# A change to a kernel

A Trainium2 kernel in raw Bass. Each change is traced through the code before it is run; then its result is given, and at the end why.

## The inputs

From the reference program:

~~~python
D_MODEL = 1024
BATCH = 1
SEQ = 512
DEPTH = 1
N_META = 16
ATT_HEADS = 8
ATT_HEAD_DIM = D_MODEL // 16
ATT_WIDTH = ATT_HEADS * ATT_HEAD_DIM
KV_LATENT = D_MODEL // 8
IDX_HEADS = 4
IDX_DIM = D_MODEL // 16
TOPK_MAX = 256
Q_BLOCK = 128
ML_HEADS = 4
ML_V_DIM = D_MODEL // 8
ML_QK_DIM = ML_V_DIM // 2
ML_WIDTH = ML_HEADS * ML_V_DIM
ML_CHUNK = 64
CONV_WIDTH = 4
GATE_SOFTCAP = 15.0
M_INIT = -1e30
D_FF = ((8 * D_MODEL // 3 + 255) // 256) * 256
LN_EPS = 1e-5
IN_SIZES = (ATT_WIDTH, KV_LATENT, IDX_HEADS * IDX_DIM, IDX_DIM, IDX_HEADS,
            2 * ML_HEADS * ML_QK_DIM, ML_WIDTH, ML_WIDTH, ML_HEADS, ML_HEADS)
D_IN = sum(IN_SIZES)
kernel_name = "hymba_dsa_mlstm_macaron_deepnorm"
_drawn_inputs = setup_inputs
def setup_inputs(seed: int = 0) -> dict:
    key = jax.random.key(seed)
    ks = jax.random.split(key, 24)
    beta = (8 * DEPTH) ** -0.25
    f32 = jnp.float32
    def nrm(k, shape, scale):
        return jax.random.normal(k, shape, f32) * scale
    return {
        "x": nrm(ks[0], (BATCH, SEQ, D_MODEL), 1.0),
        "meta_tokens": nrm(ks[1], (N_META, D_MODEL), 1.0),
        "ln1_g": 1.0 + nrm(ks[2], (DEPTH, D_MODEL), 0.02),
        "ln1_b": nrm(ks[3], (DEPTH, D_MODEL), 0.02),
        "ffn1_w_gate": nrm(ks[4], (DEPTH, D_MODEL, D_FF), D_MODEL ** -0.5),
        "ffn1_w_up": nrm(ks[5], (DEPTH, D_MODEL, D_FF), D_MODEL ** -0.5),
        "ffn1_w_down": nrm(ks[6], (DEPTH, D_FF, D_MODEL), D_FF ** -0.5 * beta),
        "w_in": nrm(ks[7], (DEPTH, D_MODEL, D_IN), D_MODEL ** -0.5),
        "w_uk": nrm(ks[8], (DEPTH, ATT_HEADS, ATT_HEAD_DIM, KV_LATENT), ATT_HEAD_DIM ** -0.5),
        "w_uv": nrm(ks[9], (DEPTH, ATT_HEADS, KV_LATENT, ATT_HEAD_DIM), KV_LATENT ** -0.5),
        "kv_norm_g": 1.0 + nrm(ks[10], (DEPTH, KV_LATENT), 0.02),
        "conv_w": nrm(ks[11], (DEPTH, CONV_WIDTH, 2 * ML_HEADS * ML_QK_DIM), CONV_WIDTH ** -0.5),
        "b_igate": nrm(ks[12], (DEPTH, ML_HEADS), 0.1),
        "b_fgate": jnp.linspace(3.0, 6.0, ML_HEADS, dtype=f32)[None, :] + nrm(ks[13], (DEPTH, ML_HEADS), 0.1),
        "ml_norm_g": 1.0 + nrm(ks[14], (DEPTH, ML_WIDTH), 0.02),
        "w_out": nrm(ks[15], (DEPTH, D_MODEL, D_MODEL), D_MODEL ** -0.5 * beta),
        "ln2_g": 1.0 + nrm(ks[16], (DEPTH, D_MODEL), 0.02),
        "ln2_b": nrm(ks[17], (DEPTH, D_MODEL), 0.02),
        "ffn2_w_gate": nrm(ks[18], (DEPTH, D_MODEL, D_FF), D_MODEL ** -0.5),
        "ffn2_w_up": nrm(ks[19], (DEPTH, D_MODEL, D_FF), D_MODEL ** -0.5),
        "ffn2_w_down": nrm(ks[20], (DEPTH, D_FF, D_MODEL), D_FF ** -0.5 * beta),
        "ln3_g": 1.0 + nrm(ks[21], (DEPTH, D_MODEL), 0.02),
        "ln3_b": nrm(ks[22], (DEPTH, D_MODEL), 0.02),
    }
def setup_inputs(seed=0):
    import zlib
    import numpy as np
    out = dict(_drawn_inputs(seed))
    spreads = {}
    factors = {'kv_norm_g': 8.0,
     'b_igate': 64.0,
     'ml_norm_g': 44.838,
     'ln2_g': 2.832,
     'ln2_b': 2.835,
     'ln3_g': 7.568,
     'ln3_b': 7.78}
    for name, (base, spread) in spreads.items():
        noise = np.random.default_rng([zlib.crc32(name.encode()), seed]).standard_normal(out[name].shape)
        drawn = base * np.exp(spread * noise) if base else spread * noise
        out[name] = __import__('jax').numpy.asarray(drawn.astype(out[name].dtype))
    for name, factor in factors.items():
        out[name] = (out[name] * factor).astype(out[name].dtype)
    return out
~~~

## The kernel

This version passes the check below. Parts that the changes do not touch are left out, as marked.

~~~python
from contextlib import ExitStack
import numpy as np
import concourse.bass as bass
from concourse import mybir
F32 = mybir.dt.float32
F32R = mybir.dt.float32r
ALU = mybir.AluOpType
ACT = mybir.ActivationFunctionType
AX = mybir.AxisListType
P = 128
D = 1024
KT = D // P
N_META = 16
SEQ = 512
T = N_META + SEQ
# ... lines 16 to 18 left out
ATT_H, ATT_D, LAT = 8, 64, 128
IDX_H = 4
TOPK = min(256, SEQ // 4)
ML_H, ML_DV = 4, 128
# ... lines 23 to 29 left out
START = [0] + [N_META + P * j for j in range(4)]
ROWS = [N_META] + [P] * 4
NT = len(START)
END = [s + r for s, r in zip(START, ROWS)]
# ... lines 34 to 47 left out
GROUPS = 2 * (NT - 1)
VW = ML_DV + 2
# ... lines 50 to 57 left out
X_LOADS = ((0, 1), (1, 2), (2, 4), (4, 6), (6, 8))
# ... lines 59 to 64 left out
HID0 = {0: 0, 2: FT}
GATE0 = {0: 0, 2: 2}
QUAD0 = {0: 0, 2: 2 * (PAIRS - 1)}
BW = 4 * P
# ... lines 69 to 74 stand in the diff
        def sb(name, shape, dt=F32, scope=ctx):
            return scope.enter_context(nc.sbuf_tensor(name, shape, dt))
        def sem(name):
            return ctx.enter_context(nc.semaphore(name))
        ps = ctx.enter_context(nc.psum_tensor("ps", [P, 8, 512], F32))
# ... lines 80 to 85 left out
        sil = sb("sil", [P, 2, T])
        ht = sb("ht", [P, 2, T])
        ident = sb("ident", [P, P])
# ... lines 89 to 91 left out
        def cols(v, p):
            return halves(v) if p == 0 else v[:, N_META:T]
        def flat(v, p):
            return v if p == 0 else v[:, N_META:T]
        def bank(b, p):
            return pair(b) if p == 0 else ps[:, b, :]
        def moving(v, p):
            if p == 0:
                return [(e, HT, v[:, e * HT:(e + 1) * HT]) for e in range(2)]
            return [(0, SEQ, v[:, N_META:T])]
        def halves(v):
            return v.rearrange("p (b n) -> p b n", b=2)
        def part(v, p, e):
            return v[:, e * HT:(e + 1) * HT] if p == 0 else v[:, N_META + e * HALF_SEQ:N_META + (e + 1) * HALF_SEQ]
        def part_bank(b, p, e):
            return ps[:, b + e, 0:(HT, HALF_SEQ)[p]]
        def parts(v, p):
            return halves(v) if p == 0 else halves(v[:, N_META:T])
        def part_banks(b, p):
            return ps[:, b:b + 2, 0:(HT, HALF_SEQ)[p]]
        split_scope = ExitStack()
        xh = sb("xh", [P, KT, T], F32R, split_scope)
        xl = sb("xl", [P, KT, T], F32R, split_scope)
        with ExitStack() as s:
            hh = sb("hh", [P, FT, T], F32R, s)
            hl = sb("hl", [P, FT, T], F32R, s)
        with ExitStack() as s:
# ... lines 119 to 121 left out
            hraw = sb("hraw", [P, FT, T], F32, s)
        with ExitStack() as s:
            qi = sb("qi", [P, 4, T], F32, s)
# ... lines 125 to 136 stand in the diff
            kvg = sb("kvg", [P, LAT], F32, s)
            bg = sb("bg", [P, 8], F32, s)
            wi = sb("wi", [P, NT, IDX_H], F32, s)
            gates = sb("gates", [P, NT, 36], F32, s)
            parted = sb("parted", [36, 2, T], F32R, s)
            picks = sb("picks", [36, 6 * P], F32R, s)
            tok = sb("tok", [P, NT, 12], F32, s)
            top8 = sb("top8", [P, 2, 8], F32, s)
            keep8 = sb("keep8", [P, 2, 8], F32, s)
            crms = sb("crms", [P, 2, NT], F32, s)
            smax = sb("smax", [P, NT, ATT_H], F32, s)
            nmax = sb("nmax", [P, NT, ATT_H], F32, s)
            rsum = sb("rsum", [P, NT, ATT_H], F32, s)
            rinv = sb("rinv", [P, NT, ATT_H], F32, s)
            bst = sb("bst", [P, ML_H * 4, 6], F32, s)
            mv = sb("mv", [P, ML_H * 4, 2], F32, s)
            mls = sb("mls", [P, 3, ML_H * 4], F32, s)
# ... lines 154 to 158 left out
        def token_block(v, k0, p, e):
            return v[:, k0:k0 + 4, e * HT:(e + 1) * HT] if p == 0 else \
                v[:, k0:k0 + 4, N_META + e * HALF_SEQ:N_META + (e + 1) * HALF_SEQ]
# ... lines 162 to 181 left out
        with ExitStack() as s:
            zrow = sb("zrow", [P, 4, D], F32, s)
            gb = sb("gb", [P, 2, D], F32, s)
        bst3 = sil[:, 0, 0:4 * KT * 6].rearrange("p (j n) -> p j n", j=4)
        mv3 = sil[:, 0, 192:200].rearrange("p (j n) -> p j n", j=4)
        sd3, rstd3 = sil[:, 0, 200:204], sil[:, 0, 204:208]
        SC_OFF = [None] + [sum(END[1:j]) for j in range(1, NT)]
# ... lines 189 to 191 left out
        for G in range(GROUPS):
# ... lines 193 to 197 left out
        st = wt_flat[:, 6 * P + 4 * SEQ:6 * P + 4 * SEQ + 8 * VW].rearrange("p (j c v) -> p j c v", j=4, c=2)
        qi_flat = qi[:, :, :].rearrange("p c t -> p (c t)")
        wts = qi_flat[:, 0:4 * SEQ].rearrange("p (j g q) -> p j g q", j=4, g=ML_H)
        place = (0, 2, 1, 3)
        kw = sil[:, :, :].rearrange("p e t -> p (e t)")[:, 0:1024].rearrange("p (i f) -> p i f", i=4)
        e_arg = sil[0:4, 0, :]
        up = upad[:, :].rearrange("p (c t) -> p c t", c=4)
# ... lines 205 to 211 stand in the diff
        ig_row, lf_row = ht[0:4, 0, :], ht[0:4, 1, :]
        def yml(h):
            return (ht if h < 2 else rows)[:, h % 2, N_META:T]
# ... lines 215 to 217 left out
        cmat = cs[:, :, 0:LAT]
        ki2 = sc[:, 0:NT * P].rearrange("p (j c) -> p j c", j=NT)
# ... lines 220 to 261 left out
        mask_ready = sem("mask_ready")
# ... lines 263 to 268 left out
        ct_turned = sem("ct_turned")
# ... lines 270 to 308 left out
        ql_ready = sem("ql_ready")
        ql_own = sem("ql_own")
        s_done = sem("s_done")
        s_masked = sem("s_masked")
# ... lines 313 to 320 stand in the diff
        y_ready = sem("y_ready")
        yt_turned = sem("yt_turned")
        ya_hi = sem("ya_hi")
        ya_lo = sem("ya_lo")
# ... lines 325 to 362 left out
        def _(sp):
            def load_x(i):
                k0, k1 = X_LOADS[i]
                sp.dma_start(x[:, k0:k1, :], a["x"][:, k0:k1, :]).then_inc(x_in[i], 16)
# ... lines 367 to 388 left out
            def load_gate_up(p, s, f, u):
                slot_free(u, False)
                for m, w in enumerate((a[f"ffn{p // 2 + 1}_w_gate"], a[f"ffn{p // 2 + 1}_w_up"])):
# ... lines 392 to 431 left out
            def load_mixer_params():
# ... lines 433 to 435 left out
                sp.dma_start(kvg[:, :], a["kv_norm_g"].broadcast_to([P, LAT])).then_inc(par_in, 16)
# ... lines 437 to 450 left out
        def _(pool):
            n_pl = [0]
            def link(ins):
                n_pl[0] += 1
                ins.then_inc(pl, 1)
                pool.wait_ge(pl, n_pl[0])
# ... lines 457 to 461 left out
            def x_lo(k, hi_sem, n, done, p):
                pool.wait_ge(hi_sem, n)
                pool.tensor_tensor(flat(xl[:, k, :], p), flat(x[:, k, :], p), flat(xh[:, k, :], p).bitcast(F32), ALU.subtract)\
                    .then_inc(done, 1)
            def sums(p):
# ... lines 467 to 469 left out
                else:
                    pool.wait_ge(nm_spread, ML_H)
                    pool.wait_ge(tok_turned, 1)
                    pool.wait_ge(yml_lo, ML_H)
# ... lines 474 to 477 left out
                def add(m, sq_slot, n):
# ... lines 479 to 481 left out
                    pool.tensor_tensor(ss, ss, flat(sil[:, sq_slot, :], p), ALU.add).then_inc(s["sums_done"], 1)
# ... lines 483 to 495 left out
            def mix_lo(n):
                u = MIX0 + n
                pool.wait_ge(w_hi, u + 1)
                pool.tensor_tensor(wlo[:, u % 2, :], wraw[:, u % 2, :], whi[:, u % 2, :].bitcast(F32), ALU.subtract)\
                    .then_inc(w_lo, 1)
            def mixer():
# ... lines 502 to 515 left out
                pool.memset(v1[:, :, :, ML_DV:VW], 1.0).then_inc(pad_ready, 1)
# ... lines 517 to 524 left out
                for j in range(1, NT):
                    pool.wait_ge(acc_done, 4 * j)
                    d = sc[:, SC_OFF[j] + START[j]:SC_OFF[j] + END[j]]
                    pool.affine_select(out=d, in_=d, compare_op=ALU.is_ge, fill=-MASKED if j == 1 else MASKED, base=0,
                                       pattern=[[-1, P]], channel_multiplier=1).then_inc(idx_masked, 1)
                def causal_mask(j):
                    pool.wait_ge(bias_ready, j)
                    d = sc[:, SC_OFF[j] + START[j]:SC_OFF[j] + END[j]]
                    pool.affine_select(out=d, in_=d, compare_op=ALU.is_ge, fill=UNPICKED, base=0,
                                       pattern=[[-1, P]], channel_multiplier=1).then_inc(mask_ready, 1)
                def decay_mask(h):
                    pool.wait_ge(exp_done, h + 1)
# ... lines 537 to 542 stand in the diff
                    pool.tensor_tensor(parted[32:36, i, N_META:T], row[:, N_META:T], parted[0:4, i, N_META:T].bitcast(F32),
                                       ALU.subtract).then_inc(parted_lo, 1)
                    pool.wait_ge(parted_lo, i + 1)
                pool.wait_ge(w_lo, MIX0 + 5)
# ... lines 547 to 551 left out
                decay_mask(0)
                decay_mask(1)
                causal_mask(2)
                mix_lo(8)
# ... lines 556 to 561 stand in the diff
                    pool.wait_ge(yml_hi, h + 1)
                    pool.tensor_tensor(xl[:, 4 + h, N_META:T], yml(h), xh[:, 4 + h, N_META:T].bitcast(F32),
                                       ALU.subtract)\
                        .then_inc(yml_lo, 1)
                causal_mask(NT - 1)
# ... lines 567 to 572 left out
            for n, q in enumerate(SHARED_ROWS):
# ... lines 574 to 577 left out
        def _(act):
            n_ac = [0]
            def link(ins):
                n_ac[0] += 1
                ins.then_inc(ac, 1)
                act.wait_ge(ac, n_ac[0])
            def hi(u, s, width, late):
                act.wait_ge(raw_in[s], landed(u, s, late))
                act.wait_ge(w_used, u - 1)
                act.activation(whi[:, s, 0:width], wraw[:, s, 0:width], ACT.Copy).then_inc(w_hi, 1)
            def input_hi():
                def x_hi(k):
                    i = [k1 > k for _, k1 in X_LOADS].index(True)
                    act.wait_ge(x_in[i], 16)
                    act.activation(xh[:, k, :], x[:, k, :], ACT.Copy).then_inc(xin_hi, 1)
                def w_first(m):
                    act.wait_ge(first_in[m], 16)
                    act.activation(first_part(whi, m), first_part(wraw, m), ACT.Copy).then_inc(first_hi, 1)
# ... lines 596 to 602 left out
                act.activation(second_parts(whi), second_parts(wraw), ACT.Copy).then_inc(w_hi, 1)
# ... lines 604 to 606 left out
                act.activation(whi[:, 1, 0:HALF_W], wraw[:, 1, 0:HALF_W], ACT.Copy).then_inc(first_hi, 1)
                act.wait_ge(raw_in[1], 32)
                act.activation(whi[:, 1, HALF_W:UW], wraw[:, 1, HALF_W:UW], ACT.Copy).then_inc(w_hi, 1)
            def ffn(p):
                s, u0, late = F[p], UNIT0[p], p > 0
                def hidden(f):
                    act.wait_ge(s["gate_done"], GATE0[p] + f + 1)
                    act.activation(cols(sil[:, f, :], p), bank(4 * f, p), ACT.Silu).then_inc(s["silu_done"], 1)
                def combined_hi(r):
                    act.wait_ge(tsum_ready, 2 * p + r + 1)
                    act.activation(combined(r, p, 0), combined_raw(r, p), ACT.Copy).then_inc(tsum_hi, 1)
                def block_hi(i, g, b):
# ... lines 619 to 624 left out
                    act.activation(block_of(whi, b), block_source(g, b), ACT.Copy).then_inc(*done)
# ... lines 626 to 630 left out
                def snap(i, g, t, e, b):
                    v = (sil, ht)[g]
                    if g == 0:
                        act.wait_ge(s["mul_done"], 2 * i + (HID0[p] + t - 1))
                    act.activation(part(v[:, t, :], p, e), ps[:, 4 * g + b, 0:(HT, HALF_SEQ)[p // 2]], ACT.Copy)\
                        .then_inc(snapped, 1)
                def gate_silu(i, t):
                    act.wait_ge(merged, count4(p, i, 0, 2 + 2 * t))
                    act.activation(flat(sil[:, t, :], p), flat(sil[:, t, :], p), ACT.Silu).then_inc(s["silu_done"], 1)
# ... lines 640 to 723 left out
            def last_rows(t):
                act.wait_ge(z_turned, KT + t)
                act.activation(zrow[:, 2 * t:2 * t + 2, D - P:D], ps[:, 5 + t, 0:HALF_SEQ].rearrange("p (j c) -> p j c", j=2),
                               ACT.Copy).then_inc(z_copied, 1)
                act.wait_ge(var3_done, t + 1)
                act.activation(sd3[:, 2 * t:2 * t + 2], mv3[:, 2 * t:2 * t + 2, 1], ACT.Sqrt).then_inc(sd3_done, 1)
            def copy_rows(m, e):
                act.wait_ge(z_turned, m + 1)
                act.activation(zrow[:, :, bass.ts(m, P)], ps[:, 4 + e, :].rearrange("p (j c) -> p j c", j=4), ACT.Copy)\
                    .then_inc(z_copied, 1)
            def square(p, m, e):
# ... lines 735 to 737 left out
                act.activation(flat(sil[:, e, :], p), flat(x[:, m, :], p), ACT.Square).then_inc(s["sq_done"], 1)
            def norm(p):
                s = F[p]
                for e in range(2):
                    act.wait_ge(s["z_done"], KT + e)
                    act.wait_ge(s["sums_done"], KT)
                    act.activation(part(sil[:, 1, :], p, e), part(x[:, KT - 1, :], p, e), ACT.Square).then_inc(s["sq_done"], 1)
                    act.wait_ge(s["stats_done"], 2 * e + 1)
                    act.activation(part(sil[:, 0, :], p, e), part_bank(4, p, e), ACT.Square).then_inc(s["mu2_done"], 1)
                    act.wait_ge(s["varc_done"], e + 1)
                    act.activation(part(sil[:, 1, :], p, e), part_bank(6, p, e), ACT.Sqrt).then_inc(s["sd_done"], 1)
# ... lines 749 to 766 left out
            def proj_out(n, src, dst, func=ACT.Copy):
                filled(act, n)
                act.activation(dst, src, func).then_inc(proj_evac, 1)
            def mixer():
                for c in range(2):
                    proj_out(c, ps[:, 2 * c, :], qi[:, c, N_META:T])
                hi(MIX0 + 2, 0, UW, False)
                for n, (j0, j1) in ((2, (0, 4)), (3, (4, 5))):
                    filled(act, n)
                    src = ps[:, 4:6, :] if n == 2 else ps[:, 6, 0:256]
                    dst = cs[:, j0:j1, :].rearrange("p j n -> p (j n)")
                    act.activation(halves(dst) if n == 2 else dst, src, ACT.Copy)
                    tiles = src.rearrange("p b (j n) -> p (b j) n", n=256) if n == 2 else src.unsqueeze(1)
                    act.activation(ki2[:, j0:j1, :].rearrange("p j (e c) -> p j e c", e=2),
                                   tiles[:, :, S_KI:S_KI + 64].unsqueeze(2).broadcast_to([P, j1 - j0, 2, 64]), ACT.Copy)\
# ... lines 782 to 786 left out
                act.activation(kit[:, 0:END[3]], ps[:, 4, 0:END[3]], ACT.Copy)
                act.activation(kit[:, END[3]:T], ps[:, 5, 0:P], ACT.Copy).then_inc(ki_ready, 1)
                proj_out(4, ps[:, 0, :], qa[:, 0, N_META:T])
                for k in range(4 * (NT - 1)):
# ... lines 791 to 794 left out
                    src = keys(ROWS[j], END[j], 4 + 2 * (k % 2))
                    dst = like_keys(sil[0:ROWS[j], k % 2, 0:END[j]], END[j])
                    act.activation(dst, src, ACT.Relu).then_inc(relu_done, 1)
                act.wait_ge(gate_in, 1)
                link(act.activation(gate[:, :, :], gate[:, :, :], ACT.Tanh, scale=1.0 / SOFTCAP))
                link(act.activation(gate2[:, :, :], gate[:, :, 4:8], ACT.Exp, scale=-SOFTCAP))
                act.activation(gate2[:, :, :], gate2[:, :, :], ACT.Ln, bias=1.0).then_inc(gate_act, 1)
                proj_out(5, ps[:, 2, :], qa[:, 1, N_META:T])
# ... lines 803 to 808 stand in the diff
                act.activation(parted[:, :, :], wt_flat[0:36, 6 * P:6 * P + 2 * T].rearrange("p (i t) -> p i t", i=2), ACT.Copy)\
                    .then_inc(picks_ready, 1)
                for c in range(2):
                    proj_out(6 + c, ps[:, 2 * c, :], qa[:, 2 + c, N_META:T])
                hi(MIX0 + 5, 1, UW, True)
                for i, row in enumerate((e_arg, lf_row)):
                    act.wait_ge(arg_ready, 1)
                    act.wait_ge(picks_ready, 2)
                    act.activation(parted[0:4, i, N_META:T], row[:, N_META:T], ACT.Copy).then_inc(parted_hi, 1)
# ... lines 818 to 822 left out
                def v_out(n, part):
                    h0 = 2 * (n - 6)
                    if part == 0:
                        proj_out(2 * n, ps[:, 0:2, :].rearrange("p b (j h v) -> p (b j) h v", j=2, h=2),
                                 v1[:, 0:4, h0:h0 + 2, 0:ML_DV])
                    else:
                        proj_out(2 * n + 1, ps[:, 2, 0:256].rearrange("p (h v) -> p h v", h=2),
                                 v1[:, 4, h0:h0 + 2, 0:ML_DV])
                        hi(MIX0 + n + 2, n % 2, UW, True)
                def o_out(use):
                    proj_out(use, ps[:, 2 * (use % 2), :], sg[:, use - 16, N_META:T], ACT.Sigmoid)
                def silu_qk(c):
                    act.wait_ge(conv_done, c + 1)
                    act.activation(qk[:, c, :], qk[:, c, :], ACT.Silu).then_inc(qk_ready, 1)
                def decays(h):
                    act.wait_ge(nm_spread, h + 1)
                    for j in range(1, NT):
# ... lines 840 to 843 left out
                def copy_num(j):
                    for c, b in ((0, 4), (1, 7)):
                        act.wait_ge(num_done, 2 * (j - 1) + c + 1)
                        act.activation(nums[:, c::2, j - 1, :], ps[:, b, 0:2 * VW].rearrange("p (h v) -> p h v", h=2),
                                       ACT.Copy).then_inc(num_copied, 1)
                qk_out(4)
                act.wait_ge(tok_turned, 1)
                tt = ps[:, 6, 0:NT * 96].rearrange("p (j a e) -> p j a e", a=3, e=32)
                act.activation(tok[:, :, 0:4], tt[:, :, 0, 0:4], ACT.Copy, scale=-1.0).then_inc(tok_ready, 1)
# ... lines 853 to 879 left out
                for h in range(QL_DVE, ATT_H):
                    act.wait_ge(ql_done, h + 1)
                    act.activation(ql[:, h, N_META:T], ps[:, 4 + h % 4, :], ACT.Copy).then_inc(ql_ready, 1)
# ... lines 883 to 890 left out
            def mlstm_hi(h):
                act.wait_ge(yml_ready, h + 1)
                act.activation(xh[:, 4 + h, N_META:T], yml(h), ACT.Copy).then_inc(yml_hi, 1)
            def attention():
                def exps(G, qs):
                    j, g = 1 + G // 2, G % 2
                    n = END[j]
                    for q in qs:
                        k = 4 * G + q
                        h = 4 * g + q
                        act.wait_ge(nmax_ready, k + 1)
                        if q == 0 and G >= 2:
                            act.wait_ge(pt_turned, TP0[G - 1])
# ... lines 904 to 918 stand in the diff
                        if G < GROUPS:
# ... lines 920 to 931 stand in the diff
                        act.activation(olt[g], ps[:, 3, :], ACT.Copy).then_inc(ol_ready, 1)
                        if G == 4:
                            hi(MIX0 + 11, 1, UW, True)
# ... lines 935 to 939 left out
                att_hi(NT - 1)
            def att_hi(j):
                act.wait_ge(yt_turned, j)
                act.activation(xh[:, 0:4, START[j]:END[j]], ps[:, 2, :].rearrange("p (c r) -> p c r", c=4),
                               ACT.Copy).then_inc(ya_hi, 1)
# ... lines 945 to 953 left out
            for q in SHARED_ROWS:
                act.wait_ge(centred, q + 1)
                v = half_row(zrow, q)
                act.activation(v, v, ACT.Copy, scale=rstd3[:, q // 2:q // 2 + 1]).then_inc(scaled, 1)
        @block.tensor
        def _(pe):
            def split_product(s, col, k, b, first, last, data, p=0, passes=(0, 1, 2)):
                w_h, w_l = whi[:, s, col:col + P], wlo[:, s, col:col + P]
                a_h, a_l = data
                for n, (w, v) in enumerate(((w_h, a_h), (w_l, a_h), (w_h, a_l))):
# ... lines 964 to 1221 left out
            def mixer():
# ... lines 1223 to 1269 left out
                pe.wait_ge(relu_done, 4 * (NT - 1))
# ... lines 1271 to 1274 left out
                mm.then_inc(ct_turned, 1)
# ... lines 1276 to 1319 left out
                for n in range(N_PROJ, MIX_UNITS):
                    for c in range(2):
# ... lines 1322 to 1326 left out
                        if (n, c) == (N_PROJ, 0):
                            pe.wait_ge(ya_lo, NT - 1)
# ... lines 1329 to 1366 left out
            def state_steps():
                pe.wait_ge(kw_ready, 4)
                pe.wait_ge(proj_evac, 16)
                for i in range(4):
                    for h in range(ML_H):
                        b, o = step_at(i, h // 2)
                        r0 = 64 * (h % 2)
                        mm = pe.matmul(ps[r0:r0 + 64, b, o:o + VW], kw[0:ROWS[i], i, h * 64:(h + 1) * 64],
                                       v1[0:ROWS[i], i, h, :], start=True, stop=True)
                    mm.then_inc(inc_done, 1)
            def scores(j):
# ... lines 1378 to 1381 left out
                for h in range(ML_H):
                    r0 = 64 * (h % 2)
                    mm = pe.matmul(ps[:, 5 + h % 2, (h // 2) * P:(h // 2 + 1) * P], qk[r0:r0 + 64, 2 + h // 2, START[j]:END[j]],
                                   qk[r0:r0 + 64, h // 2, START[j]:END[j]], start=True, stop=True)
                mm.then_inc(s_turned, 1)
            def numerators(j):
# ... lines 1388 to 1391 left out
                for p in range(2):
                    for h in (2 * p, 2 * p + 1):
                        if j > 1 and p == 0:
                            pe.wait_ge(num_copied, 2 * (j - 1) - 1 + h)
                        pe.matmul(ps[:, 4 + 3 * (h % 2), p * VW:(p + 1) * VW], wts[:, j - 1, place[h], :], v1[:, j, h, :],
                                  start=True, stop=False)
                    for h in (2 * p, 2 * p + 1):
                        r0 = 64 * (h % 2)
                        mm = pe.matmul(ps[:, 4 + 3 * (h % 2), p * VW:(p + 1) * VW], qs[r0:r0 + 64, p, (j - 1) * P:j * P],
# ... lines 1401 to 1408 left out
            def lat_queries():
                pe.wait_ge(wt_ready, 4)
                pe.wait_ge(par_in, 16 * 5)
                for h in range(ATT_H):
# ... lines 1413 to 1417 left out
                    pe.matmul(ps[:, 4 + h % 4, :], wuk[r0:r0 + 64, h // 2, :], qa[r0:r0 + 64, h // 2, N_META:T],
                              start=True, stop=True).then_inc(ql_done, 1)
            def turn_mlstm(heads):
                for h in heads:
# ... lines 1422 to 1426 left out
                    for j in range(4):
                        mm = pe.transpose(turned_head(h)[:, j * P:(j + 1) * P], nums[:, h, j, 0:ML_DV], ident[:, :])
                    mm.then_inc(hn_turned, 1)
            def attention():
                def scores(k):
                    j, h = 1 + k // ATT_H, k % ATT_H
                    n = END[j]
# ... lines 1434 to 1437 left out
                    if k == ATT_H * (NT - 2):
                        pe.wait_ge(yml_ready, ML_H)
                    parts = 1 if n <= 512 else 2
                    w = n // parts
                    for e in range(parts):
                        mm = pe.matmul(ps[:, 4 + 2 * (k % 2) + e, 0:w], ql[:, h, START[j]:END[j]],
                                       ct[:, e * w:(e + 1) * w], start=True, stop=True)
                    mm.then_inc(s_done, 1)
                def turn(G, i):
                    t = TP0[G] + i
                    if i == 0:
                        pe.wait_ge(p_ready, 4 * G + 4)
# ... lines 1450 to 1467 stand in the diff
                        pe.wait_ge(ya_lo, j - 1)
                    for h in range(ATT_H):
                        mm = pe.matmul(ps[:, 2, h * ATT_D:(h + 1) * ATT_D], olt[h // 4][:, (h % 4) * P:(h % 4 + 1) * P],
                                       wuv[:, h, :], start=True, stop=True)
                    mm.then_inc(y_done, 1)
                def turn_y(j):
                    pe.wait_ge(y_ready, j)
                    for c in range(4):
                        mm = pe.transpose(ps[:, 2, c * P:(c + 1) * P], yatt[:, c * P:(c + 1) * P], ident[:, :])
                    mm.then_inc(yt_turned, 1)
                late = None
                for G in range(GROUPS + 1):
                    last_tile = 1 + (G - 1) // 2
# ... lines 1481 to 1492 left out
                    if G >= 1:
                        for i in range(last_tile + 1):
                            if 2 <= i + 1 <= last_tile:
# ... lines 1496 to 1501 left out
                        late = last_tile if (G - 1) % 2 else None
                pe.wait_ge(yml_lo, ML_H)
                pe.wait_ge(s_masked, ATT_H * (NT - 1))
# ... lines 1505 to 1517 left out
        def _(dve):
            n_dv = [0]
            def link(ins):
                n_dv[0] += 1
                ins.then_inc(dv, 1)
                dve.wait_ge(dv, n_dv[0])
            def lo(u, s, width):
                dve.wait_ge(w_hi, u + 1)
                dve.tensor_tensor(wlo[:, s, 0:width], wraw[:, s, 0:width], whi[:, s, 0:width].bitcast(F32), ALU.subtract)\
                    .then_inc(w_lo, 1)
            def second_gate_up_lo(m):
                c = slice(m * HALF_W, (m + 1) * HALF_W)
                dve.wait_ge(w_hi, UNIT0[2] + 2)
                dve.tensor_tensor(wlo[:, 1, c], wraw[:, 1, c], whi[:, 1, c].bitcast(F32), ALU.subtract)\
                    .then_inc(w_lo if m else first_lo, 1)
            def inputs():
                def first_low(m):
                    dve.wait_ge(first_hi, m + 1)
                    dve.tensor_tensor(first_part(wlo, m), first_part(wraw, m), first_part(whi, m).bitcast(F32), ALU.subtract)\
                        .then_inc(first_lo, 1)
                def x_low(k):
                    dve.wait_ge(xin_hi, k + 1)
                    dve.tensor_tensor(xl[:, k, :], x[:, k, :], xh[:, k, :].bitcast(F32), ALU.subtract).then_inc(x_split, 1)
# ... lines 1541 to 1567 left out
            def ffn(p):
# ... lines 1569 to 1574 left out
                def combine_tokens():
                    def made(r, x0, x1):
                        dve.tensor_tensor(combined_raw(r, p), x0, x1, ALU.subtract).then_inc(tsum_ready, 1)
# ... lines 1578 to 1601 left out
                def combine_weights(i, g, n):
# ... lines 1603 to 1608 left out
                    dve.tensor_tensor(wsum(n), x0, x1, ALU.subtract if n else ALU.add).then_inc(wsum_ready, 1)
# ... lines 1610 to 1721 left out
            def norm_rows():
# ... lines 1723 to 1731 left out
                def variance(t):
# ... lines 1733 to 1736 left out
                    for j in (2 * t, 2 * t + 1):
                        ins = dve.bn_aggr(mv3[:, j, :], bst3[:, j, :])
# ... lines 1739 to 1744 left out
                def centre(q):
                    v = half_row(zrow, q)
                    dve.scalar_tensor_tensor(v, v, mv3[:, q // 2, 0:1], gain(q), ALU.subtract, ALU.mult).then_inc(centred, 1)
# ... lines 1748 to 1776 left out
            def norm(p):
# ... lines 1778 to 1788 left out
                def variance(e):
# ... lines 1790 to 1792 left out
                    dve.tensor_tensor(var, var, part(sil[:, 0, :], p, e), ALU.subtract).then_inc(s["var_done"], 1)
                    dve.wait_ge(s["var_done"], e + 1)
                    dve.tensor_scalar(var, var, eps, eps, ALU.add, ALU.max).then_inc(s["varc_done"], 1)
                def inverse(e):
                    dve.wait_ge(s["sd_done"], e + 1)
                    dve.reciprocal(part_bank(6, p, e), part(sil[:, 1, :], p, e)).then_inc(s["rstd_done"], 1)
                def centre(z, mean):
                    dve.tensor_tensor(z, z, mean, ALU.subtract).then_inc(s["sub_done"], 1)
# ... lines 1801 to 1807 left out
                def half_scales(e):
                    dve.wait_ge(s["rstd_done"], e + 1)
                    for k in range(early):
                        ins = scale(part(x[:, k, :], p, e), part_bank(6, p, e))
                        if e == 1:
                            ins.then_inc(s["norm_done"], 1)
# ... lines 1814 to 1840 left out
                for q in range(KT - OWN_LO, KT):
                    b = vec[:, V_B[p] + q:V_B[p] + q + 1]
                    dve.wait_ge(s["hi_done"], q + 1)
                    dve.scalar_tensor_tensor(flat(xl[:, q, :], p), flat(x[:, q, :], p), b,
                                             flat(xh[:, q, :], p).bitcast(F32), ALU.add, ALU.subtract)                        .then_inc(s["own_done"], 1)
            def index_scores():
# ... lines 1847 to 1854 left out
                dve.tensor_scalar(crms[:, 0, :], crms[:, 0, :], 1.0 / LAT, EPS, ALU.mult, ALU.add).then_inc(c_ms, 1)
# ... lines 1856 to 1861 left out
                dve.tensor_tensor(cmat, cmat, kvg[:, :].unsqueeze(1).broadcast_to([P, NT, LAT]), ALU.mult).then_inc(c_ready, 1)
# ... lines 1863 to 1891 left out
            def gate_rows():
# ... lines 1893 to 1905 left out
                for j in range(1, NT):
                    ins = dve.tensor_scalar(e_arg[:, START[j]:END[j]], lf_row[:, START[j]:END[j]],
                                            m_row[:, START[j] - 1:START[j]], None, ALU.add)
                ins.then_inc(arg_ready, 1)
# ... lines 1910 to 1912 left out
                dve.scalar_tensor_tensor(em_out, b_row, -1.0, m_row, ALU.mult, ALU.subtract).then_inc(row_ready, 1)
            def convolve(tiles):
                for c in tiles:
                    dve.wait_ge(proj_evac, 8 + c + 1)
                    for t in range(CONV):
                        tap = vec[:, V_CONV + 4 * t + c:V_CONV + 4 * t + c + 1]
                        src = up[:, c, t:t + T]
                        if t == 0:
                            ins = dve.tensor_scalar(qk[:, c, :], src, tap, None, ALU.mult)
                        else:
                            ins = dve.scalar_tensor_tensor(qk[:, c, :], src, tap, qk[:, c, :], ALU.mult, ALU.add)
                        if t < CONV - 1:
                            link(ins)
                    ins.then_inc(conv_done, 1)
            def decayed_queries():
                dve.wait_ge(esp_ready, 2)
                for c in range(2):
                    dve.wait_ge(qk_ready, c + 1)
                    dve.tensor_tensor(qs[:, c, :], qk[:, c, N_META:T], esp[:, c, :], ALU.mult).then_inc(qs_ready, 1)
            def decayed_keys():
                for i in range(4):
                    R = ROWS[i]
# ... lines 1935 to 1940 left out
            def states():
# ... lines 1942 to 1944 left out
                for j in range(1, 4):
                    for c in range(2):
                        b, o = (4 + 3 * c, j * VW) if j < 3 else (3, c * VW)
                        e = END[j] - 1 - N_META
                        ins = dve.scalar_tensor_tensor(st[:, j, c, :], st[:, j - 1, c, :], esp[:, c, e:e + 1],
# ... lines 1950 to 1952 left out
                ins.then_inc(st_ready, 1)
            def mlstm():
                def weights(j):
                    dve.wait_ge(s_turned, j)
                    if j == 1:
                        dve.wait_ge(wt_masked, ML_H)
# ... lines 1959 to 1964 left out
            def mlstm_norm():
                for j in range(4):
                    dve.wait_ge(num_copied, 2 * (j + 1))
                    for h in range(ML_H):
# ... lines 1969 to 1971 left out
                for q in range(ML_H * 4):
# ... lines 1973 to 1975 left out
                hj = lambda v: v.rearrange("p (h j) -> p h j", h=ML_H)
                em = tok[:, :, :].rearrange("p j e -> p e j")[:, 4:8, 1:NT]
# ... lines 1978 to 1984 left out
                for h in range(QL_DVE):
                    dve.wait_ge(ql_done, h + 1)
                    dve.tensor_copy(ql[:, h, N_META:T], ps[:, 4 + h % 4, :]).then_inc(ql_own, 1)
# ... lines 1988 to 1990 left out
            def normed_mlstm(heads):
                for h in heads:
                    for j in range(4):
                        q = h * 4 + j
                        v = nums[:, h, j, 0:ML_DV]
                        ins = dve.tensor_scalar(v, v, mv[:, q, 0:1], mls[:, 2, q:q + 1], ALU.subtract, ALU.mult)
                    ins.then_inc(hn_ready, 1)
            def gated_mlstm(heads):
                for h in heads:
                    dve.wait_ge(hn_turned, h + 1)
                    g = vec[:, V_MLG + h:V_MLG + h + 1]
                    dve.scalar_tensor_tensor(yml(h), turned_head(h), g, sg[:, h, N_META:T], ALU.mult, ALU.mult)\
                        .then_inc(yml_ready, 1)
            def attention():
                def masked(k):
                    j, h = 1 + k // ATT_H, k % ATT_H
                    n = END[j]
# ... lines 2008 to 2012 left out
                    dst, msk = (like_keys(v, n) for v in (sbuf[k % 4][:, 0:n], sc[:, SC_OFF[j]:SC_OFF[j] + n]))
# ... lines 2014 to 2027 left out
                def att_lo(j):
                    dve.wait_ge(ya_hi, j)
                    dve.tensor_tensor(xl[:, 0:4, START[j]:END[j]], ps[:, 2, :].rearrange("p (c r) -> p c r", c=4),
# ... lines 2031 to 2044 stand in the diff
                        select(4, r, r + 1)
                for G in range(GROUPS + 1):
                    last_tile = 1 + (G - 1) // 2
                    for half in range(2):
                        if G < GROUPS:
                            for q in (2 * half, 2 * half + 1):
                                masked(4 * G + q)
                        if half == 0:
# ... lines 2053 to 2066 stand in the diff
                    late_round(G, 1)
                normalise(late)
                att_lo(late)
            inputs()
# ... lines 2071 to 2097 left out
_COLUMNS = {0: [(C_QI, 256)], 1: [(C_CKV, LAT), (C_KI, S_IF - LAT), (C_IF, 8)], 2: [(C_QA, 256)], 3: [(C_QA + 256, 256)],
# ... lines 2099 to 2129 left out
~~~

## The check

Each version is built for the chip and then run in the instruction-level simulator with its race detector on. The run must end, and the outputs must be finite and agree with the reference within bounds. A version can fail by a data race, a semaphore race, a deadlock, NaN or inf, wrong values, a read of memory that it has not written, or a refusal by the build. The simulator fills memory that was never written with NaN and refuses most reads of bytes that still belong to an earlier tile.

## Change 1, to the kernel above

~~~diff
--- before.py
+++ after.py
@@ -69,6 +69,7 @@
 MASKED, TAKEN, UNPICKED = -2.0e38, -3.0e38, -1.0e30
 ABSENT = 3.2e38
 DROPS = END[1] - TOPK
+META_ROWS = 32
 def build(nc, a, out):
     ctx = ExitStack()
     with ctx:
@@ -125,12 +126,18 @@
             qa = sb("qa", [P, 4, T], F32, s)
             ql = sb("ql", [P, ATT_H, T], F32, s)
             ct = sb("ct", [P, T], F32, s)
-            cs = sb("cs", [P, NT, 256], F32, s)
+            with ExitStack() as c_scope:
+                cs = sb("cs", [P, NT, 256], F32, c_scope)
+            c_parts = sb("c_parts", [P, NT, 256], F32R, s)
+            clo, chi = c_parts[:, :, 0:LAT], c_parts[:, :, LAT:2 * LAT]
             wuk = sb("wuk", [P, 4, LAT], F32, s)
             wuv = sb("wuv", [P, ATT_H, ATT_D], F32, s)
             qk = sb("qk", [P, 4, T], F32, s)
             upad = sb("upad", [P, 4 * (T + CONV - 1)], F32, s)
-            v1 = sb("v1", [P, NT, ML_H, VW], F32, s)
+            with ExitStack() as v_scope:
+                v1 = sb("v1", [P, NT, ML_H, VW], F32, v_scope)
+            pts = sb("pts", [P, NT * ML_H * VW], F32R, s)
+            meta_c = sb("meta_c", [64, LAT], F32R, s)
             sg = sb("sg", [P, 4, T], F32, s)
             sc = sb("sc", [P, sum(END[1:])], F32, s)
             rows = sb("rows", [P, 2, T], F32, s)
@@ -205,7 +212,9 @@
         nums = upad[:, 0:ML_H * 4 * VW].rearrange("p (h j v) -> p h j v", h=ML_H, j=4)
         pbuf = [qi[:, :, :], qa[:, :, :]]
         pt_flat = v1[:, :, :, :].rearrange("p j h v -> p (j h v)")
-        sbuf = [sil[:, 0, :], sil[:, 1, :], pt_flat[:, 1024:1024 + T], pt_flat[:, 1024 + T:1024 + 2 * T]]
+        sbuf = [sil[:, 0, :], sil[:, 1, :], pt_flat[:, 2048:2048 + T], qk[:, 3, :]]
+        pt_h = [pts[:, e * 512:(e + 1) * 512] for e in range(2)]
+        pt_l = [pts[:, (2 + e) * 512:(3 + e) * 512] for e in range(2)]
         qk_flat = qk[:, :, :].rearrange("p c t -> p (c t)")
         olt = [qk_flat[:, g * 512:(g + 1) * 512] for g in range(2)]
         yatt = qk_flat[:, 1024:1536]
@@ -313,8 +322,10 @@
         nmax_ready = sem("nmax_ready")
         p_ready = sem("p_ready")
         pt_turned = sem("pt_turned")
-        pt_even = sem("pt_even")
-        pt_odd = sem("pt_odd")
+        pt_hi = sem("pt_hi")
+        pt_lo = sem("pt_lo")
+        c_hi = sem("c_hi")
+        c_lo = sem("c_lo")
         pv_step = sem("pv_step")
         ol_ready = sem("ol_ready")
         y_done = sem("y_done")
@@ -537,6 +548,14 @@
                     d = wts[:, :, place[h], :]
                     pool.affine_select(out=d, in_=d, compare_op=ALU.is_ge, fill=0.0, base=0,
                                        pattern=[[0, 4], [1, P]], channel_multiplier=-1).then_inc(wt_masked, 1)
+                def split_latents():
+                    pool.wait_ge(c_hi, 1)
+                    pool.wait_ge(ct_turned, 1)
+                    pool.tensor_tensor(clo, cmat, chi.bitcast(F32), ALU.subtract).then_inc(c_lo, 1)
+                    m = N_META
+                    link(pool.memset(meta_c[:, :].bitcast(F32), 0.0))
+                    for r in (0, 32):
+                        pool.tensor_copy(meta_c[r:r + m, :], chi[0:m, 0, :].bitcast(F32)).then_inc(c_lo, 1)
                 pool.wait_ge(idx_masked, NT - 1)
                 for i, row in enumerate((e_arg, lf_row)):
                     pool.wait_ge(parted_hi, i + 1)
@@ -556,6 +575,7 @@
                 decay_mask(2)
                 decay_mask(3)
                 mix_lo(9)
+                split_latents()
                 causal_mask(3)
                 mix_lo(N_PROJ)
                 for h in range(ML_H):
@@ -803,6 +823,7 @@
                 act.wait_ge(ct_turned, 1)
                 act.activation(ct[:, 0:END[3]], ps[:, 4, 0:END[3]], ACT.Copy)
                 act.activation(ct[:, END[3]:T], ps[:, 5, 0:P], ACT.Copy).then_inc(ct_ready, 1)
+                act.activation(chi[:, :, :], cmat, ACT.Copy).then_inc(c_hi, 1)
                 hi(MIX0 + 4, 0, UW, False)
                 act.wait_ge(pad_ready, 3)
                 act.activation(picks[:, :], wt_flat[0:36, 0:6 * P], ACT.Copy).then_inc(picks_ready, 1)
@@ -904,15 +925,14 @@
                         act.activation(pbuf[G % 2][:, q, 0:n], sbuf[k % 4][:, 0:n], ACT.Exp,
                                        bias=nmax[:, j, h:h + 1], scale=ATT_SCALE,
                                        accum_out=rsum[:, j, h:h + 1]).then_inc(p_ready, 1)
-                def copy_odd(G, tiles):
+                def weights_hi(G, tiles):
                     for i in tiles:
                         t = TP0[G] + i
-                        if t % 2 == 1:
-                            act.wait_ge(pt_turned, t + 1)
-                            if t >= 2:
-                                act.wait_ge(pv_step, t - 1)
-                            act.activation(pt_flat[0:ROWS[i], 512:1024], ps[0:ROWS[i], 1, :], ACT.Copy)\
-                                .then_inc(pt_odd, 1)
+                        R = META_ROWS if i == 0 else P
+                        act.wait_ge(pt_turned, t + 1)
+                        if t >= 2:
+                            act.wait_ge(pv_step, t - 1)
+                        act.activation(pt_h[t % 2][0:R, :], ps[0:R, t % 2, :], ACT.Copy).then_inc(pt_hi, 1)
                 late = None
                 for G in range(GROUPS + 1):
                     for half in range(2):
@@ -920,12 +940,12 @@
                             exps(G, (2 * half, 2 * half + 1))
                         if half == 0:
                             if G >= 1:
-                                copy_odd(G - 1, (0, 1))
+                                weights_hi(G - 1, (0, 1))
                         if (G, half) in HEAD_HI:
                             mlstm_hi(HEAD_HI.index((G, half)))
                     if G >= 1:
                         j, g = 1 + (G - 1) // 2, (G - 1) % 2
-                        copy_odd(G - 1, range(2, j + 1))
+                        weights_hi(G - 1, range(2, j + 1))
                         act.wait_ge(pv_step, TP0[G])
                         if G - 1 >= 2:
                             act.wait_ge(y_done, j - 1)
@@ -1450,18 +1470,28 @@
                     if t == 0:
                         pe.wait_ge(proj_evac, 2 * N_PROJ)
                     if t >= 2:
-                        pe.wait_ge(pt_even if t % 2 == 0 else pt_odd, t // 2)
+                        pe.wait_ge(pt_lo, t - 1)
                     for q in range(4):
-                        mm = pe.transpose(ps[0:ROWS[i], t % 2, q * P:(q + 1) * P], pbuf[G % 2][:, q, START[i]:END[i]],
-                                          ident[:, :])
+                        k0, k1 = (START[i], END[i]) if i else (0, META_ROWS)
+                        mm = pe.transpose(ps[0:k1 - k0, t % 2, q * P:(q + 1) * P], pbuf[G % 2][:, q, k0:k1], ident[:, :])
                     mm.then_inc(pt_turned, 1)
                 def weigh(G, i):
                     t = TP0[G] + i
-                    pe.wait_ge(pt_even if t % 2 == 0 else pt_odd, t // 2 + 1)
-                    if i == 0 and G >= 1:
-                        pe.wait_ge(ol_ready, G)
-                    pe.matmul(ps[:, 3, :], cmat[0:ROWS[i], i, :], pt_flat[0:ROWS[i], (t % 2) * 512:(t % 2 + 1) * 512],
-                              start=(i == 0), stop=(i == 1 + G // 2)).then_inc(pv_step, 1)
+                    if i == 0:
+                        pe.wait_ge(pt_hi, t + 1)
+                        if G >= 1:
+                            pe.wait_ge(ol_ready, G)
+                        pe.wait_ge(c_lo, 3)
+                        m = N_META
+                        pe.matmul(ps[:, 3, :], clo[0:m, 0, :], pt_h[t % 2][0:m, :], start=True, stop=False)
+                        pe.wait_ge(pt_lo, t + 1)
+                        pe.matmul(ps[:, 3, :], meta_c[:, :], pt_h[t % 2][0:64, :], start=False, stop=False).then_inc(pv_step, 1)
+                        return
+                    pe.wait_ge(pt_hi, t + 1)
+                    pe.matmul(ps[:, 3, :], chi[:, i, :], pt_h[t % 2], start=False, stop=False)
+                    pe.matmul(ps[:, 3, :], clo[:, i, :], pt_h[t % 2], start=False, stop=False)
+                    pe.wait_ge(pt_lo, t + 1)
+                    pe.matmul(ps[:, 3, :], chi[:, i, :], pt_l[t % 2], start=False, stop=(i == 1 + G // 2)).then_inc(pv_step, 1)
                 def project(j):
                     pe.wait_ge(ol_ready, 2 * j)
                     if j >= 2:
@@ -2031,14 +2061,16 @@
                                       xh[:, 0:4, START[j]:END[j]].bitcast(F32), ALU.subtract).then_inc(ya_lo, 1)
                 normed_mlstm((0, 1))
                 late = None
-                def copy_even(G, tiles):
+                def weights_lo(G, tiles):
                     for i in tiles:
                         t = TP0[G] + i
-                        if t % 2 == 0:
-                            dve.wait_ge(pt_turned, t + 1)
-                            if t >= 2:
-                                dve.wait_ge(pv_step, t - 1)
-                            dve.tensor_copy(pt_flat[0:ROWS[i], 0:512], ps[0:ROWS[i], 0, :]).then_inc(pt_even, 1)
+                        dve.wait_ge(pt_hi, t + 1)
+                        if i == 0:
+                            ins = dve.tensor_tensor(pt_h[t % 2][32:32 + META_ROWS, :], ps[0:META_ROWS, t % 2, :],
+                                                    pt_h[t % 2][0:META_ROWS, :].bitcast(F32), ALU.subtract)
+                        else:
+                            ins = dve.tensor_tensor(pt_l[t % 2], ps[:, t % 2, :], pt_h[t % 2].bitcast(F32), ALU.subtract)
+                        ins.then_inc(pt_lo, 1)
                 def late_round(G, place):
                     if (G, place) in LATE_AT:
                         r = LATE_ROUND + LATE_AT.index((G, place))
@@ -2053,14 +2085,14 @@
                             if late is not None:
                                 normalise(late)
                             if G >= 1:
-                                copy_even(G - 1, (0, 1))
+                                weights_lo(G - 1, (0, 1))
                             late_round(G, 0)
                         if (G, half) in ((0, 1), (2, 0)):
                             normed_mlstm((2 + G // 2,))
                         if (G, half) in HEAD_GATED:
                             gated_mlstm((HEAD_GATED.index((G, half)),))
                     if G >= 1:
-                        copy_even(G - 1, range(2, last_tile + 1))
+                        weights_lo(G - 1, range(2, last_tile + 1))
                         if late is not None:
                             att_lo(late)
                         late = last_tile if (G - 1) % 2 else None
~~~

### Trace

1. The hunks in order.
- `META_ROWS = 32`.
- `cs` and `v1` move into scopes that close at once. New F32R tensors are `c_parts` [P,5,256] (`clo` columns 0:128, `chi` 128:256), `pts` [P,2600] and `meta_c` [64,128].
- `sbuf[2]` becomes `pt_flat[:, 2048:2576]` and `sbuf[3]` becomes `qk[:, 3, :]`. `pt_h` is `pts` 0:1024 and `pt_l` is `pts` 1024:2048.
- Semaphores `pt_hi`, `pt_lo`, `c_hi`, `c_lo` replace `pt_even`, `pt_odd`.
- Pool gains `split_latents`, called after `mix_lo(9)`.
- ACT writes `chi`. `weights_hi` copies banks 0 and 1 for every tile.
- PE: `turn` transposes 32 keys for i=0, and `weigh` becomes two or three matmuls into bank 3.
- DVE: `weights_lo` replaces `copy_even`.

2. Overlay. `c_parts` has the byte size of `cs`, and `pts` (5·4·130 = 2600) that of `v1`. Each is allocated directly after the scope closes, so each takes the freed bytes. `clo` lies on `cmat` and `chi` on `cs` columns 128:256. The growth is `meta_c`, 512 bytes per partition; the total cannot be formed. `sbuf[2]` ends at 2576, inside 2600 and clear of `pts` 0:2048.

3. `chi` write: `act.activation(chi[:, :, :], cmat, ACT.Copy)`. Is `cmat` final? ACT has passed `act.wait_ge(ct_turned, 1)`. The PE's wait on `c_ready` before its transposes is in lines left out. The readers of `cs` columns 128:256 (`wi`, the gate input) are also left out. ACT has passed `act.wait_ge(gate_in, 1)` and the `relu_done` loop earlier in its stream, which places the write after the gate input was formed.

4. `clo` write: `pool.tensor_tensor(clo, cmat, chi.bitcast(F32), ALU.subtract)`, in place, behind `c_hi` ≥ 1 and `ct_turned` ≥ 1. Those cover the ACT read and the PE read of `cmat`. The old `weigh` was the later reader of `cmat`, and it now reads `chi` and `clo`. The memset is linked, and the two copies read `chi`, which `c_hi` covers. `c_lo` ends at 3 and the only wait is for 3, so the three increments cannot be confused. The second copy reads partitions 0:16 and writes 32:48, and the Trainium skill ("GPSIMD Engine Reference") has core k own partitions 16k to 16k+15 for ordinary compute; whether the build accepts this shift, it does not say. The same holds for a memset through `.bitcast(F32)` into a tensor that an F32R matmul reads. Both remain build risks.

5. Tile numbering. Group G has j = 1 + G//2 and j+1 tiles, so `TP0` runs 0, 2, 4, 7, 10, 14, 18, 23, 28 (its definition is left out; this follows from `t = TP0[G] + i`). The meta tiles are t = 0, 2, 4, 7, 10, 14, 18, 23.

6. Bank t%2. `turn` at t=2 waits `pt_lo` ≥ 1, which is the DVE op of t=0. That op waited `pt_hi` ≥ 1, so both readers of bank 0 have finished. At t=27 the wait is 26, the op of t=25, bank 1. ACT and DVE never read a bank together, because `dve.wait_ge(pt_hi, t + 1)` follows the ACT copy's completion, and ACT's next read of that bank waits `pt_turned` ≥ t+3. Each of `pt_hi` and `pt_lo` has one incrementing engine, in t order.

7. Reuse of `pt_h` and `pt_l`. ACT at t waits `pv_step` ≥ t−1, the last matmul of `weigh` t−2. The Trainium skill ("PSUM — Partial Sum Buffer") states that matmuls start and complete in program order, so the earlier matmuls of that step are finished too. DVE inherits this through `pt_hi`. The DVE read of `pt_h` at t−2 is covered, since that last matmul sat behind `pe.wait_ge(pt_lo, t + 1)`.

8. First trip, t=0. The transposes write `ps[0:32, 0, :]` from `pbuf[0][:, q, 0:32]`, inside the n = 144 columns that `exps` wrote. ACT writes `pt_h[0][0:32]`. DVE writes `pt_h[0][32:64]` from one PSUM input and one SBUF input starting at partition 0. The matmul `meta_c[:, :]` against `pt_h[0][0:64, :]` then reads only rows written under `pts`. Rows 16:32 and 48:64 are finite and meet zero rows of `meta_c`. With `clo[0:16]` against the high part, the sum is clo·hi + chi·hi + chi·lo. At t=1 `pt_h[1]` and `pt_l[1]` are written over all 128 rows before use. `pt_l[0]` is first written and read at t=6. After the subtract, tile 0 of `chi` and `clo` is read only in rows 0:16.

9. Accumulation in bank 3. `start=True` stands on the first matmul only, with 128 output partitions and 512 columns; `stop` is on the last tile's third matmul. That first matmul is a 16-row tile and the next a 64-row tile, into one bank. The PSUM notes warn about writes from different row tiles into one bank, and both of these start at row 0. The second also accumulates in program order, as in step 7.

10. Do the `pts` writes overtake readers of `v1`? The old code wrote only columns 0:1024 here, and `sbuf[2]`, `sbuf[3]` covered 1024:2080. Now 1024:2048 is written by DVE from t=1, and 2048:2576 by `masked(2)`, reaching tile 4 of `v1`. On DVE, `normed_mlstm((0, 1))` and `mlstm_norm` come first, and the latter waits `num_copied` ≥ 8, which follows the last `numerators` matmul. All `v1` reads are done by then.

11. `sbuf[3] = qk[:, 3, :]` is `qk_flat` 1584:2112. `olt` holds 0:1024 and `yatt` 1024:1536, so there is no overlap. The first write is `masked(3)`. The earlier readers include PE `scores(j)`, ordered before `numerators` and so behind `num_copied`, and PE `turn_keys`, whose transposes come before those matmuls in the PE's order. Slot reuse goes by k%4 as before.

12. Deadlock, by engine order. ACT iteration G runs exps(G; 0,1), hi(G−1; 0,1), exps(G; 2,3), hi(G−1; 2..j), the `olt` copy. DVE runs masked, masked, `normalise(late)`, lo(0,1), masked, masked, lo(2..). New edges are DVE lo(t) on ACT hi(t), and PE turn(t+2) on lo(t).
- lo(0,1) needs hi(0,1), which needs exps(G; 0,1), fed by DVE's earlier `masked`, and the turns of tiles 0 and 1.
- Those turns need lo of the previous group's last two tiles, issued in DVE's previous iteration.
- hi(2) needs turn(2), which needs lo(0), and `pv_step` from weigh(0).
- If the PE issued weigh(0) before scores 2,3 of group G, it would need only lo(0), which precedes masked(2,3). If after, the scores need only masked(0,1). Neither order closes a cycle.
- lo(2) follows masked(2,3), and hi(2) follows exps(2,3), consistently.
The PE's exact order, lines 1481 to 1501, is left out. `c_lo` ≥ 3 depends on Pool reaching `split_latents`, before `causal_mask(3)`, so ahead of anything attention-dependent.

13. Precision. The product drops only lo·lo, the same three-pass scheme as `split_product`, so the error is second order in the F32R rounding, even with `kv_norm_g` scaled by 8.

14. Weighing. No printed line gives a fault certain on every schedule. The possible ones, by order met: a build refusal of the partition-shifted Pool copy or the bitcast memset (step 4); a stale-tile or race report on the `cs`/`c_parts` overlay, whose last readers are left out (step 3). The riskiest new access is the read of `pt_h[t % 2][0:64, :]`, closed by `pe.wait_ge(pt_lo, t + 1)`. The version is expected to pass.

Verdict before the run: it passes the check (chance of passing: 62 in 100).

### Result

The version failed with a data race.

~~~text
RaceCondition: Serialization hazard (Pool instruction with Q7 core 0 writing SBUF partitions 32-47 then Pool instruction with Q7 core 2 writing SBUF partitions 32-47): the earlier instruction is Pool instruction #68 and engine Pool is only synchronized with Pool instructions through #66 when the current instruction issues; two Q7 cores both reading, or both writing, the same 16 SBUF partitions at the same time can corrupt data and hang the Pool engine (seen on trn2 hardware). Make the Pool engine wait for the earlier instruction's completion before it issues the current one.
Earlier instruction:
I-442 :  PL TensorCopy out=[dt.float32r@meta_c_set+4096:[[128, 16], [1, 128]]] in=[dt.float32@c_parts_set+128:[[1280, 16], [1, 128]]]  update:S[c_lo]++1
Current instruction:
I-444 :  PL TensorScalarAffineSelect out=[dt.float32@sc_set+688:[[1344, 128], [1, 128]]] in=[R[Pool_val_-246811958_445], dt.float32@sc_set+688:[[1344, 128], [1, 128]]] base=0 pattern=[[-1, 128]] channel_multiplier=1 compare_op=AluOpType.is_ge fill_value=nan  update:S[mask_ready]++1
~~~

## Trying a fix

The message sets two Pool instructions against each other. The earlier, #68 (I-442), is the r=32 copy of `split_latents`: its input starts at partition 0 and its output at 32, so Q7 core 0 writes partitions 32-47. The current one (I-444) increments `mask_ready` and is a 128-partition `affine_select` on `sc`, the one of `causal_mask(3)`, where core 2 writes 32-47. Pool is synchronized with itself only through #66, likely the linked memset; the copies increment `c_lo`, for which only the PE waits. Change 1's `for r in (0, 32)` copy set this off. Pool itself must wait for the copy. `parted[32:36, ...]` has the same shift and already has `pool.wait_ge(parted_lo, i + 1)`. Waiting at the end of `split_latents` protects whatever Pool instruction follows; no other printed Pool write with such a shift lacks this.

~~~diff
--- before.py
+++ after.py
@@ -557,4 +557,5 @@
                     for r in (0, 32):
                         pool.tensor_copy(meta_c[r:r + m, :], chi[0:m, 0, :].bitcast(F32)).then_inc(c_lo, 1)
+                    pool.wait_ge(c_lo, 3)
                 pool.wait_ge(idx_masked, NT - 1)
                 for i, row in enumerate((e_arg, lf_row)):
~~~

The subtract and the two copies are the only increments of `c_lo`, so 3 means that all have completed before `causal_mask(3)` issues. Pool waits only for its own issued work, which adds no deadlock cycle, no memory and no new count for the PE. The remaining risk is a fault behind this one: left-out readers of `cs` or `qk[:, 3, :]`, or the PE order in the left-out attention lines. A pass is more likely than not. Chance of passing: 76 in 100.

The patched version passed the check.

The run confirms that `pool.wait_ge(c_lo, 3)` in `split_latents` closes the reported pair and that no second fault stood behind it in the simulator; the patched version was not run on a chip. The patch cures the fault and keeps all of change 1. It gives up only Pool's overlap of the two copies with its next instruction; the subtract comes before the linked memset, for which Pool waited already. The printed code shows no other place to mend.

## Why change 1 failed

What decides the case is that two Q7 cores must not both write, or both read, the same 16 partitions at once, in whatever tensors: the message gives this rule, and the Trainium skill ("GPSIMD Engine Reference") states that consecutive Pool instructions are no barrier between cores. Before the change, `causal_mask(3)` came directly after `mix_lo(9)`, whose output and inputs all start at partition 0, as those of `causal_mask(3)` do. On trn2, such a meeting has been seen to corrupt data and hang the engine, as the message says; whether the cores meet depends on timing, and this version was not run on a chip.

The trace in hindsight. Step 4 saw the shift: "The second copy reads partitions 0:16 and writes 32:48". It cited the core-to-partition map, then filed the shift under "Both remain build risks" and never asked what separates consecutive Pool instructions. It is step 12 that names the copy's neighbour, `causal_mask(3)`, and only for deadlock. The fixed map as step 4 put it is false in general: the cores are counted from the operand's start partition, so core k handles partitions start+16k to start+16k+15, and 16k to 16k+15 is only the case of start 0. The cited page warns that a core starts the next instruction while others still write.

Step 14 missed the fault for the same reason: the printed lines hold it, with no wait for the copy's completion before the `affine_select` of `causal_mask(3)`, which waits only on `bias_ready`. The read of `pt_h[t % 2][0:64, :]` that it called the riskiest is kept by the patched version.

Both build risks were false: the build accepted the copy and the bitcast memset, and the patched version keeps them. It also keeps the `cs`/`c_parts` overlay of step 3 and the bank 3 matmuls of step 9, with no report from the simulator. Step 12's "ahead of anything attention-dependent" is not settled by the printed lines, since the earlier `causal_mask(2)` waits on `bias_ready`, whose increment is left out; the patched version shows no deadlock. The numbers in steps 2, 5 and 11 recount correctly.

To carry over. When a change adds a Pool instruction, count the Q7 cores from the start partition of each operand, and do the same for the Pool instructions before and after it. Where two different cores would both write, or both read, the same 16 partitions, even in different tensors, or one would read what the other wrote, check that Pool waits for the earlier instruction's completion before it issues the later one.
